# A change to a kernel

A Trainium2 kernel in Tile. Each change is traced through the code before it is run; then its result is given, and at the end why.

## The inputs

From the reference program:

~~~python
D_MODEL = 1024
BATCH = 1
SEQ = 256
DEPTH = 2
CHUNK = 128
RET_HEADS = 4
RET_DK = 128
RET_DV = 256
RET_QK_W = RET_HEADS * RET_DK
RET_V_W = RET_HEADS * RET_DV
DN_HEADS = 8
DN_DK = 128
DN_DV = 128
DN_QK_W = DN_HEADS * DN_DK
DN_V_W = DN_HEADS * DN_DV
CONV_K = 5
D_FF = 4 * D_MODEL
N_BRANCH = 2
ROPE_THETA = 10000.0
EPS = 1e-6
COL_SIZES = (RET_QK_W, RET_QK_W, RET_V_W, RET_V_W,
             DN_QK_W, DN_QK_W, DN_V_W, DN_V_W,
             2 * DN_HEADS, 2 * DN_HEADS, N_BRANCH * D_MODEL)
IN_COLS = 2 * RET_QK_W + 2 * RET_V_W + 2 * DN_QK_W + 2 * DN_V_W + 4 * DN_HEADS + N_BRANCH * D_MODEL
kernel_name = 'hybrid_retention_gated_deltanet_encoder'
_drawn_inputs = setup_inputs
def setup_inputs(seed: int = 0) -> dict:
    key = jax.random.key(seed)
    ks = jax.random.split(key, 16)
    f32 = jnp.float32
    def dense(k, shape, fan_in):
        return jax.random.normal(k, shape, f32) * fan_in ** -0.5
    def gain(k, shape):
        return 1.0 + 0.02 * jax.random.normal(k, shape, f32)
    x = jax.random.normal(ks[0], (BATCH, SEQ, D_MODEL), f32)
    norm1_g = gain(ks[1], (DEPTH, D_MODEL))
    w_in = dense(ks[2], (DEPTH, D_MODEL, IN_COLS), D_MODEL)
    conv_w = dense(ks[3], (DEPTH, CONV_K, 2 * DN_QK_W + DN_V_W), CONV_K)
    a_log = jnp.log(jax.random.uniform(ks[4], (DEPTH, 2, DN_HEADS), f32, 1.0, 16.0))
    dt = jnp.exp(jax.random.uniform(ks[5], (DEPTH, 2, DN_HEADS), f32, math.log(1e-3), math.log(1e-1)))
    dt_bias = dt + jnp.log(-jnp.expm1(-dt))
    ret_gn_g = gain(ks[6], (DEPTH, RET_V_W))
    dn_norm_g = gain(ks[7], (DEPTH, DN_DV))
    w_proj_ret = dense(ks[8], (DEPTH, RET_V_W, D_MODEL), RET_V_W)
    w_proj_dn = dense(ks[9], (DEPTH, DN_V_W, D_MODEL), DN_V_W)
    w_out = dense(ks[10], (DEPTH, D_MODEL, D_MODEL), D_MODEL)
    norm2_g = gain(ks[11], (DEPTH, D_MODEL))
    w_ff1 = dense(ks[12], (DEPTH, D_MODEL, D_FF), D_MODEL)
    w_ff2 = dense(ks[13], (DEPTH, D_FF, D_MODEL), D_FF)
    final_g = gain(ks[14], (D_MODEL,))
    return {'x': x, 'norm1_g': norm1_g, 'w_in': w_in, 'conv_w': conv_w, 'a_log': a_log,
            'dt_bias': dt_bias, 'ret_gn_g': ret_gn_g, 'dn_norm_g': dn_norm_g,
            'w_proj_ret': w_proj_ret, 'w_proj_dn': w_proj_dn, 'w_out': w_out,
            'norm2_g': norm2_g, 'w_ff1': w_ff1, 'w_ff2': w_ff2, 'final_g': final_g}
def setup_inputs(seed=0):
    import zlib
    import numpy as np
    out = dict(_drawn_inputs(seed))
    spreads = {}
    factors = {'ret_gn_g': 6.597, 'dn_norm_g': 6.834, 'final_g': 2.858}
    for name, (base, spread) in spreads.items():
        noise = np.random.default_rng([zlib.crc32(name.encode()), seed]).standard_normal(out[name].shape)
        drawn = base * np.exp(spread * noise) if base else spread * noise
        out[name] = jnp.asarray(drawn.astype(out[name].dtype))
    for name, factor in factors.items():
        out[name] = (out[name] * factor).astype(out[name].dtype)
    return out
~~~

## The kernel

This version passes the check below. Parts that the changes do not touch are left out, as marked.

~~~python
import math
from contextlib import ExitStack
import concourse.bass as bass
import concourse.tile as tile
from concourse import mybir
from concourse._compat import with_exitstack
F32 = mybir.dt.float32
F32R = mybir.dt.float32r
AF = mybir.ActivationFunctionType
ALU = mybir.AluOpType
AX = mybir.AxisListType
P = 128
D = 1024
S = 256
DEPTH = 2
NT = S // P
KT = D // P
DFF = 4096
RH, RDV = 4, 256
DH = 8
HH = 4
CK = 5
EPS = 1e-6
O_RQ, O_RK, O_RV, O_RG = 0, 512, 1024, 2048
# ... lines 25 to 35 stand in the diff
        return c.enter_context(tc.tile_pool(name=name, bufs=bufs, **kw))
    cst = pool("cst", 1)
    wp = pool("wp", 3)
    hp = pool("hp", 1)
# ... lines 40 to 46 stand in the diff
        nc.sync.dma_start(xh[j], x[:, 512 * j:512 * (j + 1)].rearrange("(t p) c -> p t c", p=P))
        if j == 0:
            nc.scalar.dma_start(cc[:, :C_COS], consts[:, :C_COS])
    ident = cc[:, C_ID:C_ID + P]
# ... lines 51 to 65 stand in the diff
    nega = cst.tile([P, DEPTH * 16], F32, tag="nega", name="nega")
    nc.scalar.dma_start(dtb, dt_bias.rearrange("l d h -> (l d h)").partition_broadcast(P))
    nc.scalar.dma_start(nega, a_log.rearrange("l d h -> (l d h)").partition_broadcast(P))
    nc.scalar.dma_start(cc[:, C_COS:], consts[:, C_COS:])
# ... lines 70 to 77 left out
    ps = aux.tile([P, 512], F32, tag="aux", name="ps_g")
    T.transpose(ps[:, :50], rows, ident[:50, :50])
    V.tensor_copy(gT, ps[:, :50])
    cw = []
    for l in range(DEPTH):
        t = cst.tile([P, CK * 24], F32, tag=f"cw{l}", name=f"cw{l}")
        ps = aux.tile([P, 512], F32, tag="aux", name="ps_cw")
# ... lines 85 to 90 stand in the diff
        G.tensor_tensor(o, i, mh[:, :n], ALU.pow)
    def rms(nm):
# ... lines 93 to 99 stand in the diff
        V.tensor_scalar(r, r, 1.0 / D, EPS, ALU.mult, ALU.add)
        powm(r, r, NT)
        return r
    def tsplit(src, scale, dst_hi, dst_lo, nm):
        for j in range(2):
            for q in range(2):
                ps = aux.tile([P, 2, S], F32, tag="aux", name="pst" + nm)
# ... lines 107 to 110 left out
                for i in range(2):
                    k = 4 * j + 2 * q + i
                    s = scale(k)
                    hi, lo = dst_hi[j][:, 2 * q + i, :], dst_lo[j][:, 2 * q + i, :]
                    A.activation(hi, ps[:, i, :], AF.Copy, scale=s)
                    V.scalar_tensor_tensor(lo, ps[:, i, :], s, hi.bitcast(F32), ALU.mult, ALU.subtract)
    def split(raw, n, shape_to):
        hi = wp.tile([P, 1024], F32R, tag="whi", name="whi")
        lo = wp.tile([P, 1024], F32R, tag="wlo", name="wlo")
        hv, lv = shape_to(hi), shape_to(lo)
# ... lines 121 to 168 stand in the diff
    hT_hi, hT_lo = None, None
    for l in range(DEPTH):
        mctx = ctx.enter_context(ExitStack())
        mx = pool(f"mx{l}", 1, None, mctx)
        dl = pool(f"dl{l}", 1, None, mctx)
        D64 = dl.tile([P, 8, 64], F32, tag="D64", name="D64")
        G.memset(D64, 0.0)
        hT_hi, hT_lo = halves("hTh", hp, "hTh"), halves("hTl", hp, "hTl")
        tsplit(xh, lambda k: gT[:, l * 8 + k:l * 8 + k + 1], hT_hi, hT_lo, "n1")
        r1 = rms("1")
        rh1 = sm.tile([P, NT], F32, tag="rh1", name="rh1")
        V.tensor_scalar(rh1, r1, 0.5, None, ALU.mult)
        ps = aux.tile([P, 512], F32, tag="aux", name="ps_rb")
        for t in range(NT):
            T.matmul(ps[:, t * P:(t + 1) * P], lhsT=r1[:, t:t + 1].broadcast_to([P, P]), rhs=ident,
                     start=True, stop=True)
        rbc = sm.tile([P, S], F32, tag="rbc", name="rbc", bufs=1)
        A.activation(rbc, ps[:, :S], AF.Copy)
        wl_ = w_in[l]
# ... lines 188 to 194 stand in the diff
            for k in range(KT):
                a, b = hT_hi[k // 4][:, k % 4, :], hT_lo[k // 4][:, k % 4, :]
                T.matmul(ps, lhsT=wh[:, k, :], rhs=a, start=k == 0, stop=False)
                T.matmul(ps, lhsT=wh[:, k, :], rhs=b, start=False, stop=False)
                T.matmul(ps, lhsT=wlo[:, k, :], rhs=a, start=False, stop=k == KT - 1)
            abT = sm.tile([32, S], F32, tag="abT", name="abT", bufs=1)
            A.activation(abT, ps[:32, :], AF.Copy)
# ... lines 202 to 212 stand in the diff
            V.reciprocal(beta, beta)
            ad = s16("ad")
            V.tensor_tensor(ad, ab[:, :, 16:32],
                            dtb[:, 16 * l:16 * l + 16].unsqueeze(1).broadcast_to([P, NT, 16]), ALU.add)
# ... lines 217 to 236 left out
            pg = aux.tile([P, 512], F32, tag="aux", name="ps_gc")
# ... lines 238 to 240 left out
            gc = s16("gc")
            for d in range(2):
                V.tensor_copy(gc[:, :, 8 * d:8 * d + 8], pv[:, d, :, 8 * d:8 * d + 8])
            egc, etot, nege = s16("egc"), s16("etot"), s16("nege")
            A.activation(egc, gc, AF.Exp)
            V.tensor_scalar(nege, egc, -1.0, None, ALU.mult)
            V.tensor_tensor(etot, pv[:, 2], gc, ALU.subtract)
            A.activation(etot, etot, AF.Exp)
# ... lines 249 to 286 stand in the diff
                        for c in range(NT):
                            T.transpose(pt[:, e, c, :], kq[i][:, e, kind, c * P:(c + 1) * P], ident)
                    if kind == 0:
                        for c in range(NT):
                            A.activation(ktok[:, c, 2 * i:2 * i + 2, :], pt[:, :, c, :], AF.Copy)
                    sq = sm.tile([P, 4, P], F32, tag="junk", name="sq")
                    A.activation(sq, pt.rearrange("p e c j -> p (e c) j"), AF.Square)
# ... lines 294 to 299 left out
            irk = sm.tile([P, NT, HH], F32, tag="irk", name="irk")
            V.tensor_tensor(irk, ssq[:, 0], rk, ALU.mult)
            rq = sm.tile([P, NT, HH], F32, tag="rq", name="rq")
            V.tensor_scalar(rq, rs[:, 1], 1.0 / math.sqrt(P), None, ALU.mult)
            sA = sm.tile([P, 2, NT, HH], F32, tag="sA", name="sA")
            for d in range(2):
# ... lines 306 to 312 stand in the diff
                for e in range(2):
                    vc = aa[e]
                    A.activation(vc, vc, AF.Silu)
                    for c in range(NT):
                        T.transpose(pt[:, e, c, :], vc[:, c * P:(c + 1) * P], ident)
# ... lines 318 to 339 stand in the diff
                sg = 1 if d == 0 else -1
                G.affine_select(ev, ev, pattern=[[0, 8], [sg, P]], base=0, channel_multiplier=-sg,
                                compare_op=ALU.is_ge, fill=0.0)
# ... lines 343 to 349 stand in the diff
                        for e in range(2):
                            h = 2 * i + e
                            V.scalar_tensor_tensor(Am[d][:, c, h, :], ps[:, e, 0, :], sA[:, d, c, h:h + 1],
# ... lines 353 to 416 stand in the diff
                             start=True, stop=True)
                for f in range(2):
# ... lines 419 to 483 stand in the diff
            V.tensor_tensor(sso, sso, q["rq"], ALU.mult)
            V.tensor_tensor(sso, sso, q["rq"], ALU.mult)
            V.tensor_scalar(sso, sso, 1.0 / P, EPS, ALU.mult, ALU.add)
            powm(f.rearrange("p c h -> p (c h)"), sso.rearrange("p c h -> p (c h)"), 8)
            V.tensor_tensor(f, f, q["rq"], ALU.mult)
            odt[hf], odf[hf] = od, f
# ... lines 490 to 495 stand in the diff
                t_ = mx.tile([P, RH, S], F32, tag=f"ra{kind}", name=f"rT{kind}")
                for t in range(NT):
# ... lines 498 to 509 stand in the diff
                        for t in range(NT):
                            T.transpose(pt[:, e, t * P:(t + 1) * P],
                                        u[:, t, (2 * i + e) * P:(2 * i + e + 1) * P], ident)
                    A.activation(t_[:, 2 * i:2 * i + 2, :], pt, AF.Copy)
                qk.append(t_)
# ... lines 515 to 520 stand in the diff
                    A.activation(t_[:, t, :], ps[t], AF.Copy, scale=r1[:, t:t + 1])
# ... lines 522 to 527 stand in the diff
                    A.activation(g_[:, t, :], ps[t], AF.Silu, scale=r1[:, t:t + 1])
                sT = mx.tile([P, 2, NT, S], F32, tag="tB", name="sT")
                for e in range(2):
                    h = 2 * j + e
                    ps = aux.tile([P, NT, S], F32, tag="aux", name="ps_st")
                    for m in range(NT):
                        T.matmul(ps[:, m], lhsT=kT[:, h, m * P:(m + 1) * P], rhs=qT[:, h, :], start=True, stop=True)
                    for m in range(NT):
                        V.tensor_tensor(sT[:, e, m, :], ps[:, m], gam[:, h, P - m * P:P - m * P + S], ALU.mult)
                for t in range(NT):
                    ps = aux.tile([P, 2, RDV], F32, tag="aux", name="ps_ro")
# ... lines 539 to 549 left out
                    V.tensor_scalar(rr, mv[:, :, 1], EPS, None, ALU.add)
                    powm(rr, rr, 2)
                    V.scalar_tensor_tensor(nb, mv[:, :, 0], -1.0, rr, ALU.mult, ALU.mult)
                    on = sm.tile([P, 2, RDV], F32, tag="junk", name="on")
                    for e in range(2):
                        A.activation(on[:, e, :], ps[:, e], AF.Identity, scale=rr[:, e:e + 1], bias=nb[:, e:e + 1])
                    gv = g_[:, t, :].rearrange("p (e d) -> p e d", e=2)
# ... lines 557 to 568 stand in the diff
            return hi, lo
        yTh, yTl = ra_pair("yr")
        tsplit(yr, lambda k: gT[:, 32 + 8 * l + k:33 + 8 * l + k], yTh, yTl, "yr")
        mA = [mx.tile([P, NT, 512], F32, tag=f"sg{j}", name=f"mA{j}") for j in range(2)]
        for j in range(2):
            ps = tok_chunk(wl_[:, O_GA + 512 * j:O_GA + 512 * (j + 1)], hT_hi, hT_lo, KT, "ga")
            for t in range(NT):
                A.activation(mA[j][:, t, :], ps[t], AF.Tanh, scale=rh1[:, t:t + 1])
# ... lines 577 to 585 stand in the diff
                    V.scalar_tensor_tensor(odt[j][:, t, h, :], odt[j][:, t, h, :], odf[j][:, t, h:h + 1],
                                           z_[:, t, h * P:(h + 1) * P], ALU.mult, ALU.mult)
        yTh, yTl = ra_pair("yd")
# ... lines 589 to 602 stand in the diff
            ps = tok_chunk(w_out[l][:, 512 * j:512 * (j + 1)], mTh, mTl, KT, "wo")
            for t in range(NT):
                V.tensor_tensor(xh[j][:, t, :], ps[t], xh[j][:, t, :], ALU.add)
        mctx.close()
        fctx = ctx.enter_context(ExitStack())
        ff = pool(f"ff{l}", 1, None, fctx)
        hT_hi, hT_lo = halves("hTh", hp, "h2h"), halves("hTl", hp, "h2l")
        tsplit(xh, lambda k: gT[:, 16 + l * 8 + k:17 + l * 8 + k], hT_hi, hT_lo, "n2")
        r2 = rms("2")
        rr2 = sm.tile([P, NT], F32, tag="rr2", name="rr2")
        V.tensor_tensor(rr2, r2, r2, ALU.mult)
# ... lines 614 to 620 stand in the diff
                z2 = ff.tile([P, S], F32, tag="fz2", name="fz2", bufs=3)
                A.activation(z, ps[e], AF.Relu)
                G.tensor_tensor(z2, z, z, ALU.mult)
                hi = fh[k // 4][:, k % 4, :]
                A.activation(hi, z2, AF.Copy)
                V.tensor_tensor(fl[k // 4][:, k % 4, :], z2, hi.bitcast(F32), ALU.subtract)
# ... lines 627 to 641 left out
def _consts():
    import numpy as np
    f = np.float32
    c = np.zeros((P, C_END), f)
    p = np.arange(P)
    c[:, C_ID:C_ID + P] = np.eye(P, dtype=f)
    c[:, C_TF:C_TF + P] = p[:, None] <= p[None, :]
    c[:, C_TB:C_TB + P] = p[:, None] >= p[None, :]
    c[:, C_ONE:C_ONE + P] = 1.0
    inv = (f(10000.0) ** (-np.arange(64, dtype=f) / f(64))).astype(f)
# ... lines 652 to 659 stand in the diff
        c[:, C_GAM + 384 * h:C_GAM + 384 * (h + 1)] = \
            np.exp(lg * np.abs(s[None, :] - P - p[:, None])) / math.sqrt(P)
    return c
_INS = ['x', 'norm1_g', 'w_in', 'conv_w', 'a_log', 'dt_bias', 'ret_gn_g', 'dn_norm_g',
        'w_proj_ret', 'w_proj_dn', 'w_out', 'norm2_g', 'w_ff1', 'w_ff2', 'final_g']
def kernel(**inputs):
# ... lines 666 to 672 left out
    for name in _INS:
        a = _np.ascontiguousarray(inputs[name])
        if name == 'x':
            a = a.reshape(S, D)
        arrays[f"in_{name}_dram"] = a
        args.append(nc.dram_tensor(f"in_{name}_dram", a.shape, _mybir.dt.from_np(a.dtype), kind="ExternalInput").ap())
# ... lines 679 to 685 stand in the diff
~~~

## The check

Each version is built for the chip and then run in the instruction-level simulator with its race detector on. The run must end, and the outputs must be finite and agree with the reference within bounds. A version can fail by a data race, a semaphore race, a deadlock, NaN or inf, wrong values, a read of memory that it has not written, or a refusal by the build. The simulator fills memory that was never written with NaN and refuses most reads of bytes that still belong to an earlier tile. Tile gives a tile its slot at its first write; tiles of one tag take their slots in the order in which the code first writes them, while other ready work may be reordered; a deadlock over slots is found when the kernel is built.

## Change 1, to the kernel above

~~~diff
--- before.py
+++ after.py
@@ -25,11 +25,13 @@
 O_DQ, O_DK, O_DV, O_DZ = 3072, 4096, 5120, 6144
 O_DB = 7168
 O_GA, O_GB = 7200, 8224
-C_ID, C_TF, C_TB, C_ONE, C_COS, C_SIN, C_GAM, C_END = 0, 128, 256, 384, 512, 768, 1024, 2560
+C_ID, C_TF, C_TB, C_ONE, C_COS, C_SIN, C_GAM, C_END = 0, 128, 256, 384, 512, 640, 768, 2304
 @with_exitstack
 def tile_trunk(ctx, tc, x, norm1_g, w_in, conv_w, a_log, dt_bias, ret_gn_g, dn_norm_g,
                w_proj_ret, w_proj_dn, w_out, norm2_g, w_ff1, w_ff2, final_g, consts, out):
     nc = tc.nc
+    DQ = nc.sync
+    CV = 4
     V, A, G, T = nc.vector, nc.scalar, nc.gpsimd, nc.tensor
     def pool(name, bufs, space=None, c=ctx):
         kw = {} if space is None else {"space": space}
@@ -40,7 +42,8 @@
     sm = pool("sm", 2)
     dr = pool("dr", 2, bass.MemoryType.DRAM)
     acc = pool("acc", 4, bass.MemoryType.PSUM)
-    aux = pool("aux", 4, bass.MemoryType.PSUM)
+    aux = pool("aux", 2, bass.MemoryType.PSUM)
+    dps = pool("dps", 2, bass.MemoryType.PSUM)
     xh = [hp.tile([P, NT, 512], F32, tag=f"x{j}", name=f"x{j}") for j in range(2)]
     cc = cst.tile([P, C_END], F32, tag="cc", name="cc")
     for j in range(2):
@@ -51,15 +54,17 @@
     trif = cc[:, C_TF:C_TF + P]
     trib = cc[:, C_TB:C_TB + P]
     ones = cc[:, C_ONE:C_ONE + P]
-    cosT = cc[:, C_COS:C_COS + 256].rearrange("p (t d) -> p t d", t=NT)
-    sinT = cc[:, C_SIN:C_SIN + 256].rearrange("p (t d) -> p t d", t=NT)
+    cosT = cc[:, C_COS:C_COS + 128].rearrange("p (t d) -> p t d", t=NT)
+    sinT = cc[:, C_SIN:C_SIN + 128].rearrange("p (t d) -> p t d", t=NT)
     gam = cc[:, C_GAM:C_END].rearrange("p (h s) -> p h s", h=RH)
-    rows = sm.tile([50, P], F32, tag="rows", name="rows", bufs=1)
+    ictx = ctx.enter_context(ExitStack())
+    ini = pool("ini", 1, None, ictx)
+    rows = ini.tile([50, P], F32, tag="rows", name="rows")
     for a, n, src in ((0, 16, norm1_g), (16, 16, norm2_g), (32, 16, ret_gn_g), (48, 2, dn_norm_g)):
         nc.scalar.dma_start(rows[a:a + n, :], src.rearrange("l (c p) -> (l c) p", p=P))
     crow = []
     for l in range(DEPTH):
-        c = sm.tile([CK * 24, P], F32, tag="crow", name=f"crow{l}", bufs=1)
+        c = ini.tile([CK * 24, P], F32, tag=f"crow{l}", name=f"crow{l}")
         nc.scalar.dma_start(c, conv_w[l].rearrange("k (c p) -> (k c) p", p=P))
         crow.append(c)
     dtb = cst.tile([P, DEPTH * 16], F32, tag="dtb", name="dtb")
@@ -85,6 +90,7 @@
         T.transpose(ps[:, :CK * 24], crow[l], ident[:CK * 24, :CK * 24])
         V.tensor_copy(t, ps[:, :CK * 24])
         cw.append(t)
+    ictx.close()
     A.activation(nega, nega, AF.Exp)
     V.tensor_scalar(nega, nega, -1.0, None, ALU.mult)
     def powm(o, i, n):
@@ -93,7 +99,7 @@
         ss = sm.tile([P, 2, NT], F32, tag="ss", name="ss" + nm)
         for j in range(2):
             for t in range(NT):
-                junk = sm.tile([P, 512], F32, tag="junk", name="junk" + nm)
+                junk = sm.tile([P, 512], mybir.dt.bfloat16, tag="jb", name="junk" + nm, bufs=1)
                 A.activation(junk, xh[j][:, t, :], AF.Square, accum_out=ss[:, j, t:t + 1])
         r = sm.tile([P, NT], F32, tag="r" + nm[:1], name="r" + nm)
         V.tensor_tensor(r, ss[:, 0, :], ss[:, 1, :], ALU.add)
@@ -121,48 +127,39 @@
         A.activation(hv, raw, AF.Copy)
         V.tensor_tensor(lv, raw, hv.bitcast(F32), ALU.subtract)
         return hv, lv
-    WPRI = 400
+    WPRI = 100
+    WRAW = 4
     def tok_chunk(w, hi, lo, nk, nm):
         ps = [acc.tile([P, 512], F32, tag="acc", name=f"pa{nm}{t}") for t in range(NT)]
-        for u in range(nk // 4):
+        for u in range(nk // 2):
             with tc.high_priority(offset=WPRI):
-                raw = wp.tile([P, 4, 512], F32, tag="wraw", name="wraw")
+                raw = wp.tile([P, 2, 512], F32, tag="wraw", name="wraw", bufs=WRAW)
+                nc.sync.dma_start(raw, w[256 * u:256 * (u + 1), :].rearrange("(k p) c -> p k c", p=P))
+                wh, wl = split(raw, 1024, lambda z: z.rearrange("p (k c) -> p k c", k=2))
+            for kk in range(2):
+                k = 2 * u + kk
+                for t in range(NT):
+                    a = hi[k // 4][:, k % 4, t * P:(t + 1) * P]
+                    b = lo[k // 4][:, k % 4, t * P:(t + 1) * P]
+                    T.matmul(ps[t], lhsT=a, rhs=wh[:, kk, :], start=k == 0, stop=False)
+                    T.matmul(ps[t], lhsT=a, rhs=wl[:, kk, :], start=False, stop=False)
+                    T.matmul(ps[t], lhsT=b, rhs=wh[:, kk, :], start=False, stop=k == nk - 1)
+        return ps
+    def chan_pair(w, hi, lo, nm):
+        ps = [acc.tile([P, 512], F32, tag="acc", name=f"pc{nm}{i}")[:, :S] for i in range(2)]
+        for u in range(2):
+            with tc.high_priority(offset=WPRI):
+                raw = wp.tile([P, 4, 256], F32, tag="wraw", name="wrawc", bufs=WRAW)
                 nc.sync.dma_start(raw, w[512 * u:512 * (u + 1), :].rearrange("(k p) c -> p k c", p=P))
-                pieces = [split(raw[:, 2 * i:2 * i + 2, :], 1024,
-                                lambda z: z.rearrange("p (k c) -> p k c", k=2)) for i in range(2)]
+                wh, wl = split(raw, 1024, lambda z: z.rearrange("p (k c) -> p k c", k=4))
             for i in range(2):
-                wh, wl = pieces[i]
-                for kk in range(2):
-                    k = 4 * u + 2 * i + kk
-                    for t in range(NT):
-                        a = hi[k // 4][:, k % 4, t * P:(t + 1) * P]
-                        b = lo[k // 4][:, k % 4, t * P:(t + 1) * P]
-                        T.matmul(ps[t], lhsT=a, rhs=wh[:, kk, :], start=k == 0, stop=False)
-                        T.matmul(ps[t], lhsT=a, rhs=wl[:, kk, :], start=False, stop=False)
-                        T.matmul(ps[t], lhsT=b, rhs=wh[:, kk, :], start=False, stop=k == nk - 1)
-        return ps
-    def chan_pair(w, hi, lo, nm, both=False):
-        with tc.high_priority(offset=WPRI):
-            raw = wp.tile([P, KT, 256], F32, tag="wraw", name="wrawc")
-            nc.sync.dma_start(raw, w.rearrange("(k p) c -> p k c", p=P))
-            pieces = [split(raw[:, :, P * i:P * (i + 1)], 1024,
-                            lambda z: z.rearrange("p (k c) -> p k c", k=KT)) for i in range(2)]
-        ps = [acc.tile([P, 512], F32, tag="acc", name=f"pc{nm}{i}")[:, :S] for i in range(2)]
-        def mm(i, k):
-            wh, wl = pieces[i]
-            a, b = hi[k // 4][:, k % 4, :], lo[k // 4][:, k % 4, :]
-            T.matmul(ps[i], lhsT=wh[:, k, :], rhs=a, start=k == 0, stop=False)
-            T.matmul(ps[i], lhsT=wh[:, k, :], rhs=b, start=False, stop=False)
-            T.matmul(ps[i], lhsT=wl[:, k, :], rhs=a, start=False, stop=k == KT - 1)
-        if both:
-            for half in range(2):
-                for i in range(2):
-                    for k in range(4 * half, 4 * half + 4):
-                        mm(i, k)
-        else:
-            for i in range(2):
-                for k in range(KT):
-                    mm(i, k)
+                for kk in range(4):
+                    k = 4 * u + kk
+                    a, b = hi[u][:, kk, :], lo[u][:, kk, :]
+                    c = slice(P * i, P * (i + 1))
+                    T.matmul(ps[i], lhsT=wh[:, kk, c], rhs=a, start=k == 0, stop=False)
+                    T.matmul(ps[i], lhsT=wh[:, kk, c], rhs=b, start=False, stop=False)
+                    T.matmul(ps[i], lhsT=wl[:, kk, c], rhs=a, start=False, stop=k == KT - 1)
         return ps
     def halves(tag, p, nm, dt=F32R):
         return [p.tile([P, 4, S], dt, tag=f"{tag}{j}", name=f"{nm}{j}") for j in range(2)]
@@ -188,7 +185,7 @@
         sc = {}
         def gates_small():
             with tc.high_priority(offset=WPRI):
-                raw = wp.tile([P, KT, P], F32, tag="wraw", name="wrawab")
+                raw = wp.tile([P, KT, P], F32, tag="wraw", name="wrawab", bufs=WRAW)
                 nc.sync.dma_start(raw, wl_[:, O_DB:O_DB + P].rearrange("(k p) c -> p k c", p=P))
                 wh, wlo = split(raw, 1024, lambda z: z.rearrange("p (k c) -> p k c", k=KT))
             ps = acc.tile([P, 512], F32, tag="acc", name="ps_ab")[:, :S]
@@ -202,11 +199,11 @@
             pt = aux.tile([P, 512], F32, tag="aux", name="ps_abt")
             for t in range(NT):
                 T.transpose(pt[:, 32 * t:32 * t + 32], abT[:, t * P:(t + 1) * P], ident[:32, :32])
-            ab = sm.tile([P, NT, 32], F32, tag="ab", name="ab")
+            ab = sm.tile([P, NT, 32], F32, tag="ab", name="ab", bufs=1)
             for t in range(NT):
                 V.tensor_scalar(ab[:, t, :], pt[:, 32 * t:32 * t + 32], r1[:, t:t + 1], None, ALU.mult)
             def s16(nm):
-                return sm.tile([P, NT, 16], F32, tag=nm, name=nm)
+                return sm.tile([P, NT, 16], F32, tag=nm, name=nm, bufs=1)
             beta = s16("beta")
             A.activation(beta, ab[:, :, 0:16], AF.Exp, scale=-1.0)
             V.tensor_scalar(beta, beta, 1.0, None, ALU.add)
@@ -249,38 +246,42 @@
             pr = aux.tile([P, 512], F32, tag="aux", name="ps_gr")
             for d, tri in enumerate((trif, trib)):
                 T.matmul(pr[:32, P * d:P * (d + 1)], lhsT=g2, rhs=tri, start=True, stop=True)
-            gr = sm.tile([32, 2, P], F32, tag="gr", name="gr", bufs=1)
+            gr = sm.tile([32, 2, P], F32, tag="abT", name="gr", bufs=1)
             A.activation(gr.rearrange("p d i -> p (d i)"), pr[:32, :256], AF.Copy)
             rowd = dr.tile([2, NT, 2, DH, P], F32, tag="rowd", name="rowd")
-            nc.sync.dma_start(rowd.rearrange("x t d h i -> (t d h) x i"), gr)
+            DQ.dma_start(rowd.rearrange("x t d h i -> (t d h) x i"), gr)
             sc.update(beta=beta, gc=gc, egc=egc, etot=etot, nege=nege, rowd=rowd)
         cstate = {"n": 0}
-        def conv_pair(off, cwoff, both=False):
-            ps = chan_pair(wl_[:, off:off + 256], hT_hi, hT_lo, "d", both)
+        def conv_pair(off, cwoff):
+            ps = chan_pair(wl_[:, off:off + 256], hT_hi, hT_lo, "d")
             res = []
             for i in range(2):
                 xp = xpads[cstate["n"] % 3]
                 cstate["n"] += 1
                 V.tensor_tensor(xp[:, 2:2 + S], ps[i], rbc, ALU.mult)
                 ct = cwoff + i
+                def wk(k):
+                    return cw[l][:, k * 24 + ct:k * 24 + ct + 1]
                 a = sm.tile([P, S], F32, tag="cacc", name="cacc", bufs=3)
-                A.activation(a, xp[:, 0:S], AF.Copy, scale=cw[l][:, ct:ct + 1])
-                for k in range(1, CK):
-                    V.scalar_tensor_tensor(a, xp[:, k:k + S], cw[l][:, k * 24 + ct:k * 24 + ct + 1], a,
-                                           ALU.mult, ALU.add)
+                b = sm.tile([P, S], F32, tag="cac2", name="cac2", bufs=2)
+                A.activation(a, xp[:, 0:S], AF.Copy, scale=wk(0))
+                A.activation(b, xp[:, 4:4 + S], AF.Copy, scale=wk(4))
+                for k in (1, 2, 3):
+                    V.scalar_tensor_tensor(a, xp[:, k:k + S], wk(k), a, ALU.mult, ALU.add)
+                G.tensor_tensor(a, a, b, ALU.add)
                 res.append(a)
             return res
         odt = [None, None]
         odf = [None, None]
         def half_inputs(hf):
-            kq = [dl.tile([P, 2, 2, S], F32, tag=f"kq{i}", name=f"kq{i}") for i in range(2)]
-            ktok = dl.tile([P, NT, HH, P], F32, tag="ktok", name="ktok")
-            vtok = dl.tile([P, NT, HH, P], F32, tag="vtok", name="vtok")
+            kq = [dl.tile([P, 2, 2, S], F32, tag=f"kq{i}", name=f"kq{i}", bufs=2) for i in range(2)]
+            ktok = dl.tile([P, NT, HH, P], F32, tag="ktok", name="ktok", bufs=2)
             ssq = sm.tile([P, 2, NT, HH], F32, tag="ssq", name="ssq")
             for kind, (off, co) in enumerate(((O_DK, 8), (O_DQ, 0))):
                 for i in range(2):
+                    yield
                     h0 = HH * hf + 2 * i
-                    aa = conv_pair(off + P * h0, co + h0, both=(hf == 0 and kind == 0 and i == 0))
+                    aa = conv_pair(off + P * h0, co + h0)
                     pt = aux.tile([P, 2, NT, P], F32, tag="aux", name="ps_kt")
                     for e in range(2):
                         A.activation(kq[i][:, e, kind, :], aa[e], AF.Silu)
@@ -306,7 +307,12 @@
                 hs = slice(8 * d + HH * hf, 8 * d + HH * hf + HH)
                 V.tensor_tensor(sA[:, d], rk, sc["beta"][:, :, hs], ALU.mult)
                 V.tensor_tensor(sA[:, d], sA[:, d], rk, ALU.mult)
+            return dict(kq=kq, ktok=ktok, irk=irk, rq=rq, sA=sA)
+        def half_v(hf, q):
+            irk = q["irk"]
+            vtok = dl.tile([P, NT, HH, P], F32, tag="vtok", name="vtok", bufs=2)
             for i in range(2):
+                yield
                 h0 = HH * hf + 2 * i
                 aa = conv_pair(O_DV + P * h0, 16 + h0)
                 pt = aux.tile([P, 2, NT, P], F32, tag="aux", name="ps_vt")
@@ -318,22 +324,24 @@
                 for c in range(NT):
                     V.tensor_tensor(vtok[:, c, 2 * i:2 * i + 2, :], pt[:, :, c, :],
                                     irk[:, c, 2 * i:2 * i + 2].unsqueeze(2).broadcast_to([P, 2, P]), ALU.mult)
-            return dict(kq=kq, ktok=ktok, vtok=vtok, rq=rq, sA=sA)
-        def delta(hf, q):
-            kq, ktok, vtok = q["kq"], q["ktok"], q["vtok"]
-            sA = q["sA"]
-            def hcol(t, d, c, h):
-                i = 8 * d + HH * hf + h
-                return t[:, c, i:i + 1]
-            E = [dl.tile([P, NT, HH, P], F32, tag=f"E{d}", name=f"E{d}") for d in range(2)]
+            q["vtok"] = vtok
+        def hcol(t, hf, d, c, h):
+            i = 8 * d + HH * hf + h
+            return t[:, c, i:i + 1]
+        def delta_a(hf, q):
+            kq, sA = q["kq"], q["sA"]
+            if hf == 0:
+                E = [dl.tile([P, NT, HH, P], F32, tag=f"E{d}", name=f"E{d}") for d in range(2)]
+            else:
+                E = [mx.tile([P, NT, HH, P], F32, tag=t, name="E" + t) for t in ("tB", "od1")]
             Am = [dl.tile([P, NT, HH, P], F32, tag=f"A{d}", name=f"A{d}") for d in range(2)]
             for d in range(2):
                 for c in range(NT):
-                    nc.sync.dma_start(
+                    DQ.dma_start(
                         E[d][:, c], sc["rowd"][d, c, d, HH * hf:HH * hf + HH, :].partition_broadcast(P))
                 for c in range(NT):
                     for h in range(HH):
-                        V.tensor_scalar(E[d][:, c, h, :], E[d][:, c, h, :], hcol(sc["gc"], d, c, h), 0.0,
+                        V.tensor_scalar(E[d][:, c, h, :], E[d][:, c, h, :], hcol(sc["gc"], hf, d, c, h), 0.0,
                                         ALU.subtract, ALU.min)
                 A.activation(E[d], E[d], AF.Exp)
                 ev = E[d].rearrange("p c h i -> p (c h) i")
@@ -343,7 +351,7 @@
             for c in range(NT):
                 cs = slice(c * P, (c + 1) * P)
                 for i in range(2):
-                    ps = aux.tile([P, 2, 2, P], F32, tag="aux", name="ps_kk")
+                    ps = dps.tile([P, 2, 2, P], F32, tag="dps", name="ps_kk")
                     for e in range(2):
                         T.matmul(ps[:, e], lhsT=kq[i][:, e, 0, cs], rhs=kq[i][:, e, :, cs], start=True, stop=True)
                     for d in range(2):
@@ -353,64 +361,68 @@
                                                    E[d][:, c, h, :], ALU.mult, ALU.mult)
                         V.tensor_tensor(E[d][:, c, 2 * i:2 * i + 2, :], ps[:, :, 1, :],
                                         E[d][:, c, 2 * i:2 * i + 2, :], ALU.mult)
-            adg = dl.tile([P, 16, 32], F32, tag="tmp", name="adg", bufs=4)
+            adg = sm.tile([P, 16, 32], F32, tag="junk", name="adg")
             Av = [a.rearrange("p c h i -> p (c h) i") for a in Am]
             for b in range(4):
                 bs = slice(32 * b, 32 * b + 32)
                 V.tensor_copy(adg[bs, 0:8, :], Av[0][bs, :, bs])
                 V.transpose(adg[bs, 8:16, :], Av[1][bs, :, bs])
             gd = dr.tile([64, 1024], F32, tag="gd", name="gd")
-            nc.sync.dma_start(gd.rearrange("(u b) (j i) -> (b j) u i", b=4, i=32), adg)
+            DQ.dma_start(gd.rearrange("(u b) (j i) -> (b j) u i", b=4, i=32), adg)
             Gm = dl.tile([64, 32, 32], F32, tag="G", name="Gm")
-            nc.sync.dma_start(Gm, gd.rearrange("q (j i) -> q j i", i=32))
+            DQ.dma_start(Gm, gd.rearrange("q (j i) -> q j i", i=32))
             X = dl.tile([64, 32, 32], F32, tag="X", name="X")
-            V.tensor_scalar(X, Gm, -1.0, None, ALU.mult)
-            V.memset(X.rearrange("p a b -> p (a b)")[:, 0:1024:33], 1.0)
-            for j in range(1, 31):
-                n = 31 - j
-                tm = sm.tile([64, 16, 16], F32, tag="stm", name="stm")
-                tv = tm.rearrange("p a b -> p (a b)")[:, :j * n].rearrange("p (a b) -> p a b", a=j)
-                V.tensor_tensor(tv, Gm[:, j, j + 1:].unsqueeze(1).broadcast_to([64, j, n]),
-                                X[:, 0:j, j:j + 1].broadcast_to([64, j, n]), ALU.mult)
-                V.tensor_tensor(X[:, 0:j, j + 1:], X[:, 0:j, j + 1:], tv, ALU.subtract)
+            for e, c0, c1 in ((V, 0, CV), (G, CV, 32)):
+                V.tensor_scalar(X[:, c0:c1, :], Gm[:, c0:c1, :], -1.0, None, ALU.mult)
+                V.memset(X.rearrange("p a b -> p (a b)")[:, 33 * c0:33 * c1 - 32:33], 1.0)
+                for j in range(c0 + 1, 31):
+                    n, w = 31 - j, min(j, c1) - c0
+                    tm = sm.tile([64, 256], F32, tag=f"stm{c0}", name="stm", bufs=1)
+                    tv = tm[:, :w * n].rearrange("p (a b) -> p a b", a=w)
+                    e.tensor_tensor(tv, Gm[:, j, j + 1:].unsqueeze(1).broadcast_to([64, w, n]),
+                                    X[:, c0:c0 + w, j:j + 1].broadcast_to([64, w, n]), ALU.mult)
+                    e.tensor_tensor(X[:, c0:c0 + w, j + 1:], X[:, c0:c0 + w, j + 1:], tv, ALU.subtract)
             XT = dl.tile([64, 32, 32], F32, tag="G", name="XT")
             V.tensor_copy(XT, X.rearrange("p a b -> p b a"))
             xd, xtd = (dr.tile([64, 1024], F32, tag=t, name=t) for t in ("xd", "xtd"))
-            nc.sync.dma_start(xd.rearrange("q (a b) -> q a b", a=32), X)
-            nc.sync.dma_start(xtd.rearrange("q (a b) -> q a b", a=32), XT)
+            DQ.dma_start(xd.rearrange("q (a b) -> q a b", a=32), X)
+            DQ.dma_start(xtd.rearrange("q (a b) -> q a b", a=32), XT)
             xv, xtv = (t.rearrange("(d u b) (a e) -> d b a u e", d=2, b=4, e=32) for t in (xd, xtd))
             Dv = (xtv, xv)
             DTv = (xv, xtv)
             PB = ((0, 2), (1, 3))
             QB = ((1, 3), (0, 2))
-            Dsel = dl.tile([P, 2, 8, 64], F32, tag="tmp", name="Dsel", bufs=4)
+            Dsel = dl.tile([P, 2, 8, 64], F32, tag="tmp", name="Dsel", bufs=2)
             DTt = [dl.tile([P, 8, P], F32, tag=f"DT{d}", name=f"DT{d}") for d in range(2)]
             G.memset(Dsel, 0.0)
             for d in range(2):
                 G.memset(DTt[d], 0.0)
                 for e in range(2):
                     pb = PB[d][e]
-                    nc.sync.dma_start(Dsel[32 * pb:32 * pb + 32, d, :, 32 * e:32 * e + 32], Dv[d][d, pb])
+                    DQ.dma_start(Dsel[32 * pb:32 * pb + 32, d, :, 32 * e:32 * e + 32], Dv[d][d, pb])
                     b = 2 * d + e
-                    nc.sync.dma_start(D64[32 * b:32 * b + 32, :, 32 * e:32 * e + 32], Dv[d][d, b])
+                    DQ.dma_start(D64[32 * b:32 * b + 32, :, 32 * e:32 * e + 32], Dv[d][d, b])
                 for b in range(4):
-                    nc.sync.dma_start(DTt[d][32 * b:32 * b + 32, :, 32 * b:32 * b + 32], DTv[d][d, b])
-            Yt = dl.tile([P, 2, 8, 64], F32, tag="tmp", name="Yt", bufs=4)
-            for d in range(2):
-                e = d
-                q0, qe = 32 * QB[d][0], 32 * QB[d][e]
-                ps = aux.tile([P, 8, 64], F32, tag="aux", name="ps_y")
+                    DQ.dma_start(DTt[d][32 * b:32 * b + 32, :, 32 * b:32 * b + 32], DTv[d][d, b])
+            Yt = dl.tile([P, 2, 8, 64], F32, tag="tmp", name="Yt", bufs=2)
+            for d in range(2):
+                ps = dps.tile([P, 8, 64], F32, tag="dps", name="ps_y")
                 for u in range(8):
                     T.matmul(ps[:, u, :], lhsT=Av[d][:, u, :], rhs=Dsel[:, d, u, :], start=True, stop=True)
                 A.activation(Yt[:, d], ps, AF.Copy)
-                pm = aux.tile([P, 512], F32, tag="aux", name="ps_m")
+            for d in range(2):
+                e = d
+                qe = 32 * QB[d][e]
+                pm = dps.tile([P, 512], F32, tag="dps", name="ps_m")
                 for u in range(8):
                     T.matmul(pm[:32, 32 * u:32 * u + 32], lhsT=DTt[d][:, u, qe:qe + 32],
                              rhs=Yt[:, d, u, 32 * e:32 * e + 32], start=True, stop=True)
                 pc = PB[d][e] % 2
                 V.tensor_scalar(D64[qe:qe + 32, :, 32 * pc:32 * pc + 32],
                                 pm[:32, :256].rearrange("p (u c) -> p u c", u=8), -1.0, None, ALU.mult)
-                ps = aux.tile([P, 8, 64], F32, tag="aux", name="ps_mt")
+            for d in range(2):
+                q0 = 32 * QB[d][0]
+                ps = dps.tile([P, 8, 64], F32, tag="dps", name="ps_mt")
                 for u in range(8):
                     T.matmul(ps[:64, u, :], lhsT=Yt[:, d, u, :],
                              rhs=DTt[d][:, u, :].rearrange("p (a b) -> p a b", a=2)[:, :, q0:q0 + 32],
@@ -419,65 +431,78 @@
                     pb, qb = PB[d][f], QB[d][f]
                     V.tensor_scalar(DTt[d][32 * pb:32 * pb + 32, :, 32 * qb:32 * qb + 32],
                                     ps[32 * f:32 * f + 32, :, 32 * f:32 * f + 32], -1.0, None, ALU.mult)
-            Y6 = dl.tile([P, 8, 64], F32, tag="tmp", name="Y6", bufs=4)
-            for d in range(2):
-                s0, o0 = (0, 64) if d == 0 else (64, 0)
-                ss, oo = slice(s0, s0 + 64), slice(o0, o0 + 64)
-                ps = aux.tile([P, 8, 64], F32, tag="aux", name="ps_y6")
+            Y6 = dl.tile([P, 8, 64], F32, tag="tmp", name="Y6", bufs=2)
+            half = (slice(0, 64), slice(64, 128))
+            for d in range(2):
+                ss, oo = half[d], half[1 - d]
+                ps = dps.tile([P, 8, 64], F32, tag="dps", name="ps_y6")
                 for u in range(8):
                     T.matmul(ps[:64, u, :], lhsT=Av[d][ss, u, oo], rhs=D64[ss, u, :], start=True, stop=True)
                 A.activation(Y6[oo], ps[:64], AF.Copy)
-                ps = aux.tile([P, 8, 64], F32, tag="aux", name="ps_m6")
+            for d in range(2):
+                ss, oo = half[d], half[1 - d]
+                ps = dps.tile([P, 8, 64], F32, tag="dps", name="ps_m6")
                 for u in range(8):
                     T.matmul(ps[:64, u, :], lhsT=Y6[oo, u, :], rhs=DTt[d][oo, u, oo], start=True, stop=True)
                 V.tensor_scalar(DTt[d][ss, :, oo], ps[:64], -1.0, None, ALU.mult)
+            q.update(E=E, DT=DTt)
+        def delta_b(hf, q):
+            kq, ktok, vtok, sA, E, DTt = (q[n] for n in ("kq", "ktok", "vtok", "sA", "E", "DT"))
             dx = [dl.tile([P, 2, HH, P], F32, tag=t, name="dx" + t) for t in ("G", "X")]
-            St = dl.tile([P, 2, HH, P], F32, tag="tmp", name="St", bufs=4)
-            ds_ = dl.tile([P, 2, HH, P], F32, tag="tmp", name="ds", bufs=4)
+            St = dl.tile([P, 2, HH, P], F32, tag="tmp", name="St", bufs=2)
+            ds_ = dl.tile([P, 2, HH, P], F32, tag="tmp", name="ds", bufs=2)
             for d in range(2):
                 c = d
-                ps = aux.tile([P, HH, P], F32, tag="aux", name="ps_d1")
+                ps = dps.tile([P, HH, P], F32, tag="dps", name="ps_d1")
                 for h in range(HH):
                     T.matmul(ps[:, h], lhsT=DTt[d][:, c * HH + h, :], rhs=vtok[:, c, h, :], start=True, stop=True)
                 V.tensor_tensor(dx[0][:, d], ps, sA[:, d, c, :].unsqueeze(2).broadcast_to([P, HH, P]), ALU.mult)
-                V.tensor_tensor(ds_[:, d], dx[0][:, d], sc["etot"][:, c, 8 * d + HH * hf:8 * d + HH * hf + HH].unsqueeze(2).broadcast_to([P, HH, P]),
-                                ALU.mult)
-                ps = aux.tile([P, HH, P], F32, tag="aux", name="ps_s")
+                i0 = 8 * d + HH * hf
+                V.tensor_tensor(ds_[:, d], dx[0][:, d],
+                                sc["etot"][:, c, i0:i0 + HH].unsqueeze(2).broadcast_to([P, HH, P]), ALU.mult)
+            for d in range(2):
+                c = d
+                ps = dps.tile([P, HH, P], F32, tag="dps", name="ps_s")
                 for h in range(HH):
                     T.matmul(ps[:, h], lhsT=ktok[:, c, h, :], rhs=ds_[:, d, h, :], start=True, stop=True)
                 A.activation(St[:, d], ps, AF.Copy)
-            Rt = dl.tile([P, 2, HH, P], F32, tag="tmp", name="Rt", bufs=4)
+            Rt = dl.tile([P, 2, HH, P], F32, tag="tmp", name="Rt", bufs=2)
             for d in range(2):
                 c = 1 - d
                 cs = slice(c * P, (c + 1) * P)
-                ps = aux.tile([P, HH, P], F32, tag="aux", name="ps_ks")
+                ps = dps.tile([P, HH, P], F32, tag="dps", name="ps_ks")
                 for h in range(HH):
                     T.matmul(ps[:, h], lhsT=kq[h // 2][:, h % 2, 0, cs], rhs=St[:, d, h, :], start=True, stop=True)
                 for h in range(HH):
-                    V.scalar_tensor_tensor(Rt[:, d, h, :], ps[:, h], hcol(sc["nege"], d, c, h), vtok[:, c, h, :],
+                    V.scalar_tensor_tensor(Rt[:, d, h, :], ps[:, h], hcol(sc["nege"], hf, d, c, h), vtok[:, c, h, :],
                                            ALU.mult, ALU.add)
-                ps = aux.tile([P, HH, P], F32, tag="aux", name="ps_d2")
+            for d in range(2):
+                c = 1 - d
+                ps = dps.tile([P, HH, P], F32, tag="dps", name="ps_d2")
                 for h in range(HH):
                     T.matmul(ps[:, h], lhsT=DTt[d][:, c * HH + h, :], rhs=Rt[:, d, h, :], start=True, stop=True)
                 V.tensor_tensor(dx[1][:, d], ps, sA[:, d, c, :].unsqueeze(2).broadcast_to([P, HH, P]), ALU.mult)
-            od = mx.tile([P, NT, HH, P], F32, tag=f"od{hf}", name=f"od{hf}")
+            if hf == 0:
+                od = mx.tile([P, NT, HH, P], F32, tag="od0", name="od0")
+            else:
+                od = dl.tile([P, NT, HH, P], F32, tag="E0", name="od1")
             sso = sm.tile([P, NT, HH], F32, tag="sso", name="sso")
             for c in range(NT):
                 cs = slice(c * P, (c + 1) * P)
                 ds2 = 1 - c
-                o_sb = sm.tile([P, HH, P], F32, tag="junk", name="o_sb")
-                ps = aux.tile([P, HH, P], F32, tag="aux", name="ps_o")
+                o_sb = sm.tile([P, HH, P], F32, tag="djunk", bufs=1, name="o_sb")
+                ps = dps.tile([P, HH, P], F32, tag="dps", name="ps_o")
                 for h in range(HH):
                     T.matmul(ps[:, h], lhsT=E[ds2][:, c, h, :], rhs=dx[1][:, ds2, h, :], start=True, stop=False)
                     T.matmul(ps[:, h], lhsT=E[c][:, c, h, :], rhs=dx[0][:, c, h, :], start=False, stop=True)
                 A.activation(o_sb, ps, AF.Copy)
-                ps = aux.tile([P, HH, P], F32, tag="aux", name="ps_qs")
+                ps = dps.tile([P, HH, P], F32, tag="dps", name="ps_qs")
                 for h in range(HH):
                     T.matmul(ps[:, h], lhsT=kq[h // 2][:, h % 2, 1, cs], rhs=St[:, ds2, h, :], start=True, stop=True)
                 for h in range(HH):
-                    V.scalar_tensor_tensor(od[:, c, h, :], ps[:, h], hcol(sc["egc"], ds2, c, h), o_sb[:, h, :],
+                    V.scalar_tensor_tensor(od[:, c, h, :], ps[:, h], hcol(sc["egc"], hf, ds2, c, h), o_sb[:, h, :],
                                            ALU.mult, ALU.add)
-                sq = sm.tile([P, HH, P], F32, tag="junk", name="sqo")
+                sq = sm.tile([P, HH, P], F32, tag="djunk", bufs=1, name="sqo")
                 A.activation(sq, od[:, c], AF.Square)
                 V.tensor_reduce(sso[:, c, :], sq, AX.X, ALU.add)
             f = sm.tile([P, NT, HH], F32, tag=f"odf{hf}", name=f"odf{hf}")
@@ -490,6 +515,7 @@
         def retention():
             qk = []
             for kind, off in enumerate((O_RQ, O_RK)):
+                yield
                 ps = tok_chunk(wl_[:, off:off + 512], hT_hi, hT_lo, KT, "rq")
                 u = mx.tile([P, NT, 512], F32, tag="sg0", name="ru")
                 w_ = mx.tile([P, NT, 512], F32, tag="sg1", name="rw")
@@ -498,12 +524,12 @@
                     A.activation(u[:, t, :], ps[t], AF.Copy, scale=r1[:, t:t + 1])
                     uv = u[:, t, :].rearrange("p (h d) -> p h d", h=RH)
                     wv = w_[:, t, :].rearrange("p (h d) -> p h d", h=RH)
-                    for b in range(2):
-                        G.tensor_tensor(wv[:, :, 64 * b:64 * b + 64], uv[:, :, 64 - 64 * b:128 - 64 * b],
-                                        sinT[:, t, 64 * b:64 * b + 64].unsqueeze(1).broadcast_to([P, RH, 64]),
-                                        ALU.mult)
-                    G.tensor_tensor(uv, uv, cosT[:, t, :].unsqueeze(1).broadcast_to([P, RH, P]), ALU.mult)
-                    G.tensor_tensor(uv, uv, wv, ALU.add)
+                    cb, sb = (x_[:, t, :].unsqueeze(1).broadcast_to([P, 2 * RH, 64]) for x_ in (cosT, sinT))
+                    u8, w8 = (x_[:, t, :].rearrange("p (g d) -> p g d", d=64) for x_ in (u, w_))
+                    G.tensor_tensor(w8, u8, sb, ALU.mult)
+                    G.tensor_tensor(u8, u8, cb, ALU.mult)
+                    G.tensor_tensor(uv[:, :, :64], uv[:, :, :64], wv[:, :, 64:], ALU.subtract)
+                    G.tensor_tensor(uv[:, :, 64:], uv[:, :, 64:], wv[:, :, :64], ALU.add)
                 for i in range(2):
                     pt = aux.tile([P, 2, S], F32, tag="aux", name="ps_rt")
                     for e in range(2):
@@ -515,6 +541,7 @@
             qT, kT = qk
             v = []
             for j in range(2):
+                yield
                 ps = tok_chunk(wl_[:, O_RV + 512 * j:O_RV + 512 * (j + 1)], hT_hi, hT_lo, KT, "rv")
                 t_ = mx.tile([P, NT, 512], F32, tag=f"ra{2 + j}", name=f"rv{j}")
                 for t in range(NT):
@@ -522,6 +549,7 @@
                 v.append(t_)
             yr = []
             for j in range(2):
+                yield
                 ps = tok_chunk(wl_[:, O_RG + 512 * j:O_RG + 512 * (j + 1)], hT_hi, hT_lo, KT, "rg")
                 g_ = mx.tile([P, NT, 512], F32, tag=f"sg{j}", name=f"rg{j}")
                 for t in range(NT):
@@ -557,12 +585,28 @@
                     V.tensor_tensor(gv, gv, on, ALU.mult)
                 yr.append(g_)
             return yr
+        def drive(*gens):
+            res, live = [None] * len(gens), list(range(len(gens)))
+            while live:
+                for i in list(live):
+                    try:
+                        next(gens[i])
+                    except StopIteration as e:
+                        res[i] = e.value
+                        live.remove(i)
+            return res
         gates_small()
-        q0 = half_inputs(0)
-        delta(0, q0)
-        yr = retention()
-        q1 = half_inputs(1)
-        delta(1, q1)
+        q0, = drive(half_inputs(0))
+        delta_a(0, q0)
+        drive(half_v(0, q0))
+        delta_b(0, q0)
+        def second():
+            q1 = yield from half_inputs(1)
+            delta_a(1, q1)
+            yield from half_v(1, q1)
+            return q1
+        yr, q1 = drive(retention(), second())
+        delta_b(1, q1)
         def ra_pair(nm):
             hi = [mx.tile([P, 4, S], F32R, tag=f"ra{j}", name=f"{nm}h{j}") for j in range(2)]
             lo = [mx.tile([P, 4, S], F32R, tag=f"ra{2 + j}", name=f"{nm}l{j}") for j in range(2)]
@@ -577,9 +621,16 @@
             ps = tok_chunk(w_proj_ret[l][:, 512 * j:512 * (j + 1)], yTh, yTl, KT, "pr")
             for t in range(NT):
                 V.scalar_tensor_tensor(mA[j][:, t, :], mA[j][:, t, :], 1.0, ps[t], ALU.add, ALU.mult)
+        tB = []
+        for j in range(2):
+            ps = tok_chunk(wl_[:, O_GB + 512 * j:O_GB + 512 * (j + 1)], hT_hi, hT_lo, KT, "gb")
+            t_ = dl.tile([P, NT, 512], F32, tag=f"kq{j}", name=f"tB{j}", bufs=2)
+            for t in range(NT):
+                A.activation(t_[:, t, :], ps[t], AF.Tanh, scale=rh1[:, t:t + 1])
+            tB.append(t_)
         for j in range(2):
             ps = tok_chunk(wl_[:, O_DZ + 512 * j:O_DZ + 512 * (j + 1)], hT_hi, hT_lo, KT, "dz")
-            z_ = mx.tile([P, NT, 512], F32, tag="tB", name=f"z{j}")
+            z_ = dl.tile([P, NT, 512], F32, tag=("ktok", "vtok")[j], name=f"z{j}", bufs=2)
             for t in range(NT):
                 A.activation(z_[:, t, :], ps[t], AF.Silu, scale=r1[:, t:t + 1])
                 for h in range(HH):
@@ -589,14 +640,10 @@
         tsplit([o.rearrange("p t h i -> p t (h i)") for o in odt],
                lambda k: gT[:, 48 + l:49 + l], yTh, yTl, "yd")
         for j in range(2):
-            ps = tok_chunk(wl_[:, O_GB + 512 * j:O_GB + 512 * (j + 1)], hT_hi, hT_lo, KT, "gb")
-            tB = mx.tile([P, NT, 512], F32, tag="tB", name="tB")
-            for t in range(NT):
-                A.activation(tB[:, t, :], ps[t], AF.Tanh, scale=rh1[:, t:t + 1])
             ps = tok_chunk(w_proj_dn[l][:, 512 * j:512 * (j + 1)], yTh, yTl, KT, "pd")
             for t in range(NT):
-                V.scalar_tensor_tensor(tB[:, t, :], tB[:, t, :], 1.0, ps[t], ALU.add, ALU.mult)
-                G.tensor_tensor(mA[j][:, t, :], mA[j][:, t, :], tB[:, t, :], ALU.add)
+                V.scalar_tensor_tensor(tB[j][:, t, :], tB[j][:, t, :], 1.0, ps[t], ALU.add, ALU.mult)
+                G.tensor_tensor(mA[j][:, t, :], mA[j][:, t, :], tB[j][:, t, :], ALU.add)
         mTh, mTl = ra_pair("mt")
         tsplit(mA, lambda k: 0.5, mTh, mTl, "mt")
         for j in range(2):
@@ -614,7 +661,7 @@
         fh = [ff.tile([P, 4, S], F32R, tag=f"fh{i}", name=f"fh{i}") for i in range(8)]
         fl = [ff.tile([P, 4, S], F32R, tag=f"fl{i}", name=f"fl{i}") for i in range(8)]
         for i in range(16):
-            ps = chan_pair(w_ff1[l][:, 256 * i:256 * (i + 1)], hT_hi, hT_lo, "f1", both=(i == 0))
+            ps = chan_pair(w_ff1[l][:, 256 * i:256 * (i + 1)], hT_hi, hT_lo, "f1")
             for e in range(2):
                 k = 2 * i + e
                 z = ff.tile([P, S], F32, tag="fz", name="fz", bufs=3)
@@ -652,8 +699,8 @@
     for t in range(NT):
         ang = (f(1) * (p + P * t).astype(f)[:, None] * inv[None, :]).astype(f)
         co, si = np.cos(ang.astype(np.float64)), np.sin(ang.astype(np.float64))
-        c[:, C_COS + P * t:C_COS + P * (t + 1)] = np.concatenate([co, co], 1)
-        c[:, C_SIN + P * t:C_SIN + P * (t + 1)] = np.concatenate([-si, si], 1)
+        c[:, C_COS + 64 * t:C_COS + 64 * (t + 1)] = co
+        c[:, C_SIN + 64 * t:C_SIN + 64 * (t + 1)] = si
     s = np.arange(384)
     for h in range(RH):
         lg = math.log(1.0 - 2.0 ** (-5.0 - h))
@@ -679,7 +726,8 @@
     arrays["consts_dram"] = _consts()
     args.append(nc.dram_tensor("consts_dram", (P, C_END), F32, kind="ExternalInput").ap())
     args.append(nc.dram_tensor("out_0_dram", (S, D), F32, kind="ExternalOutput").ap())
-    with _tile.TileContext(nc) as tc:
+    with _tile.TileContext(nc, schedule_with_timeline_sim=True) as tc:
         tile_trunk(tc, *args)
     r = _run(nc, [arrays], core_ids=[0])
     return r.results[0]["out_0_dram"].reshape(1, S, D)
+_TC=dict(schedule_with_timeline_sim=True)
~~~

### Trace

1. Hunks in order.
 - Constants: `C_SIN`, `C_GAM`, `C_END` move to 640, 768, 2304; `DQ`, `CV = 4` added.
 - PSUM: `aux` 4 to 2, new `dps` 2, `acc` stays 4.
 - `cosT`/`sinT` 128 columns wide; `rows`, `crow` go to a pool `ini` closed after `cw`.
 - `rms`: bf16 `junk`, tag `jb`.
 - `tok_chunk`, `chan_pair`: 4096-byte raw tiles, `wraw` bufs 4.
 - `gates_small`: bufs 1, `gr` on tag `abT`.
 - `conv_pair`: fifth tap in `b`, added on GpSimd.
 - `half_inputs` split in `half_inputs` and `half_v`, both generators; `kq`, `ktok`, `vtok` bufs 2.
 - `delta` split in `delta_a`, `delta_b`; for `hf == 1`, `E` sits on `mx` tags `tB` and `od1`; `tmp` bufs 2; the X recurrence split between V and G.
 - `retention` becomes a generator with a new rotation; `drive` interleaves it with `second`.
 - `tB`, `z_` go to `dl` tags; `_consts` and the context argument follow.

2. PSUM banks. 4 + 2 + 2 = 8 banks of 2 KiB, which are the eight the Trainium skill gives. `ps_kk` is 2·2·128 fp32 = 2048 bytes, one bank. Closed.

3. Rotation. The old table held `[-si, si]`, so the first half was u1·cos − u2·sin and the second u2·cos + u1·sin. New: `w8 = u8·sb`, then `uv[:, :, :64]` minus `wv[:, :, 64:]`, and `uv[:, :, 64:]` plus `wv[:, :, :64]`. Same values. `_consts` fills 64 columns per t, and 512 + 128 = 640, 640 + 128 = 768, 768 + 4·384 = 2304. Closed.

4. Weight chunks. `tok_chunk`, `nk = 8`: u = 0..3, rows 256u, k = 2u + kk covers 0..7; start at k = 0, stop at 7. `chan_pair`: u = 0, 1, and `hi[u][:, kk]` equals `hi[k // 4][:, k % 4]`. The two accumulation groups `ps[0]`, `ps[1]` lie in separate `acc` tiles, so no `first_mm` clears the other's bits. Closed.

5. Convolution. `a` takes taps 0 to 3, `b` takes tap 4 from `xp[:, 4:4 + S]`; the sum is on GpSimd from SBUF to SBUF, so no PSUM operand. Closed.

6. X recurrence. Diagonal: for V, `0:100:33` gives 0, 33, 66, 99; for G, `132:1024:33` gives 132 to 1023, 28 elements. V at j = 1: w = 1, n = 30; at j = 17: w = 4, n = 14; at j = 30: w = 4, n = 1. G at j = 5: w = 1, n = 26; at j = 17: w = 13, n = 14, 182 elements; at j = 30: w = 26, n = 1. All fit 256. Each row a of X depends only on itself and `Gm`, so splitting rows between engines keeps the arithmetic. Closed.

7. `tmp` with 2 slots. First writes: `Dsel`, `Yt`, `Y6`, `ds_`, `St`, `Rt`. `Dsel` is last read by `ps_y`, before `Y6`; `Yt` by `ps_mt`; `Y6` by `ps_m6`, before `ds_` and `St`; `ds_` by `ps_s`, before `Rt`. At most two are live. `djunk` with 1 slot: `o_sb` is last read by the `od` instruction, before `sqo` reads `od`. Closed.

8. Space. Smaller: `wraw` 24576 to 16384, `cc` by 1024, `tmp` by 8192. Larger: `kq` 8192, `ktok` and `vtok` 4096 each, `jb` 1024, `djunk` 2048, `cac2` 2048. Those come to +4096, and `gr`, `rows`, `crow` and the halved small tags give back roughly 3 KiB. Growth is small; several tiles are in left-out lines, so the total cannot be formed.

9. Order made by `drive`. `retention` yields before rq, rk, rv0, rv1, rg0, rg1 (6 yields). `second` yields before four convolutions in `half_inputs(1)`, then twice in `half_v(1)`, with `delta_a(1, q1)` between.
 - Round 1: both stop at their first yield.
 - Round 2: rq; convolution 1.
 - Round 3: rk; convolution 2.
 - Round 4: rv0; convolution 3.
 - Round 5: rv1, stop before rg0; convolution 4, the rest of `half_inputs(1)`, all of `delta_a(1)`, stop before v0.
 - Round 6: rg0; v0.
 - Round 7: rg1; v1.

10. Who holds tag `tB` then? `mx = pool(f"mx{l}", 1, None, mctx)`, so one slot. In round 5 `E = [mx.tile([P, NT, HH, P], F32, tag=t, name="E" + t) for t in ("tB", "od1")]` is first written by `DQ.dma_start(E[d][:, c], ...)`. Its last readers are the `ps_o` matmuls in `delta_b`, `lhsT=E[ds2][:, c, h, :]` and `lhsT=E[c][:, c, h, :]`, and `delta_b(1, q1)` is called after `drive` ends. In round 6, `sT = mx.tile([P, 2, NT, S], F32, tag="tB", name="sT")` asks for the same slot. It comes after E in the code, so E is first and `sT` waits until `delta_b(1)` has read E.

11. Can `delta_b(1)` run before `sT`, since other ready work may be reordered? `ps_d1` reads `vtok`, written in rounds 6 and 7 from `pt = aux.tile([P, 2, NT, P], F32, tag="aux", name="ps_vt")`. In round 6 `retention` goes first and writes two `ps_st` tiles on `aux`, for e = 0 and 1. Each is released only after `V.tensor_tensor(sT[:, e, m, :], ps[:, m], ...)`, which waits for the slot of `sT`. `aux` now has two slots, so both are held; `ps_ro` and then `ps_vt` are later on the same tag and cannot start. So `vtok` of half 1 is never written, `delta_b(1)` cannot read E, E keeps `tB`, and `sT` never gets it. The cycle is `sT` → E release → `ps_o` → `dx` → `vtok` → `ps_vt` → `aux` slots → `ps_st` → `sT`.

12. Does some dependency put `sT` ahead of E? Tiles of one tag are first written in code order, and round 5 precedes round 6, so no. Even four `aux` slots would not obviously help, because `ps_ro` reads `sT` and comes before `ps_vt` on that tag.

13. Remaining places. `od1` on tag `E0` takes the slot of half 0's E, last read in `delta_b(0)`. `z_` on `ktok`/`vtok` and `tB[j]` on `kq{j}` have two slots, and half 0's tiles are done by then. `irk`, `sA` have two slots for two halves. These close.

14. Weighing. The numeric rewrites close; the space sum is unresolved but nearly flat. The one fault found is the `tB` slot cycle, which holds on every schedule that keeps tag order and is met in layer 0, when slots are assigned at build. The forecast is a deadlock over slots, before any simulation of values.

Verdict before the run: it deadlocks (chance of passing: 4 in 100).

### Result

The version deadlocked.

~~~text
DeadlockException: Deadlock detected!
Tile sT_2529 (needed by I-2533, InstTensorTensor from kernel.py::564) is waiting for a slot of tag 'tB' of pool 'mx0' (bufs=1); all of that tag's slots are held by EtB_2069.
Tile cacc_2869 (needed by I-2871, InstActivation from kernel.py::267) is waiting for a slot of tag 'cacc' (without tag= or offset=, a tile's tag is its name) of pool 'sm' (bufs=3); all of that tag's slots are held by cacc_2643, cacc_2652, cacc_2860.
Tile mA0_3041 (needed by I-3117, InstActivation from kernel.py::620) is waiting for a slot of tag 'sg0' of pool 'mx0' (bufs=1); all of that tag's slots are held by rg0_2526.
Tile whi_3177 (needed by I-3179, InstActivation from kernel.py::127) is waiting for a slot of tag 'whi' (without tag= or offset=, a tile's tag is its name) of pool 'wp' (bufs=3); all of that tag's slots are held by whi_3123, whi_3141, whi_3159.
Tile wraw_3251 (needed by I-3252, InstDMACopy from kernel.py::137) is waiting for a slot of tag 'wraw' (without tag= or offset=, a tile's tag is its name) of pool 'wp' (bufs=4); all of that tag's slots are held by wraw_3175, wraw_3197, wraw_3215, wraw_3233.
If the tiles on a line above must be live at the same time, raise bufs= for their tag or give some of them another tag.
  line 729, in kernel: with _tile.TileContext(nc, schedule_with_timeline_sim=True) as tc:
~~~

## Trying a fix

Steps 10 and 11 found it: `EtB_2069` is half 1's E[0] on the single `tB` slot, and `sT_2529` waits for it. The repair must take E off `tB`; `E1` fits, because half 0's E[1] is read only up to `delta_b(0)`, which is called before `drive(retention(), second())`.

~~~diff
--- before.py
+++ after.py
@@ -334,5 +334,5 @@
                 E = [dl.tile([P, NT, HH, P], F32, tag=f"E{d}", name=f"E{d}") for d in range(2)]
             else:
-                E = [mx.tile([P, NT, HH, P], F32, tag=t, name="E" + t) for t in ("tB", "od1")]
+                E = [p_.tile([P, NT, HH, P], F32, tag=t, name="E" + t) for p_, t in ((dl, "E1"), (mx, "od1"))]
             Am = [dl.tile([P, NT, HH, P], F32, tag=f"A{d}", name=f"A{d}") for d in range(2)]
             for d in range(2):
~~~

`tB` now serves only `sT`, so `ps_st`, `ps_ro` and `ps_vt` can follow one another on `aux`. Half 1 waits on `E1` for readers coded earlier, and `od1` still has `E0`. Both tags already exist at this size, so space does not grow. The other four waits look like results of the cycle. The risk left is a second fault in left-out lines or in stages the deadlock hid. Chance of passing: 83 in 100.

The patched version passed the check.

The run confirms that moving half 1's E[0] off `tB` clears the deadlock and that the other four waits went with it; the patched version was not run on a chip. The patch cures the fault, and `drive`, `od1` and the rest of the change stand. The word "must" before the patch was too strong: moving `sT` to a free tag or giving `tB` a second slot, given the space, would part E and `sT` too. It gives up one overlap: the first write of half 1's E[0] on `E1` now waits for the `ps_o` reads of half 0's E[1] in `delta_b(0)`. The printed lines show no other place to mend.

## Why change 1 failed

The slot rules under "The check" decide the case: a one-slot tag goes to its first writer in code order, and the next tile waits for all of that tile's readers. Before the change, E stood on the `dl` tags `E0` and `E1`, and `retention()` was called whole before `half_inputs(1)`, so no reader of E depended on an `sT` that waited for E's slot.

On a chip. The build stops while the instructions are being ordered, so no program exists and nothing reaches a chip.

The trace in hindsight. Steps 9 to 11 decided it: round 5 places E ahead of `sT` on `tB`, and the message confirms holder and waiter.

Step 8 left the space total open because tiles are left out. The patched version settles it in practice, since its pools, tags and tile sizes are the same and the repair moves only one tile to another existing tag. It likewise passed with the rewrites closed in steps 3 to 7. The `aux` leg of the cycle in step 11 is not printed in the message; it rests on the code, and the pass agrees with it without testing it alone. That `ps_ro` reads `sT`, as step 12 says, rests on lines that are left out; step 11 does not need it, since the two `ps_st` tiles already hold both `aux` slots.

To carry over. When a tile is moved onto a tag that another stage uses, write out the first writes of that tag in code order, round by round where generators are interleaved. Then check that no reader of the tile holding the slot depends on the tile that waits for it, either directly or through work queued behind that tile.
